# A change to a kernel

A Trainium2 kernel in Tile. Each change is traced through the code before it is run; then its result is given, and at the end why.

## The inputs

From the reference program:

~~~python
D_MODEL = 1024
BATCH = 1
SEQ = 1024
DEPTH = 2
DEC_BATCH = 1
DEC_SEQ = 1024
PAST_LEN = 128
N_EVEN = (DEPTH + 1) // 2
N_ODD = DEPTH // 2
EPS = 1e-5
D_SSD = D_MODEL
SSD_HEAD_DIM = 64
SSD_HEADS = D_SSD // SSD_HEAD_DIM
SSD_GROUPS = 2
SSD_STATE = 64
SSD_CHUNK = 128
D_CONV = 5
CONV_CH = D_SSD + 2 * SSD_GROUPS * SSD_STATE
D_ATT = D_MODEL
DA_HEAD_DIM = 64
DA_HEADS = D_ATT // (2 * DA_HEAD_DIM)
Q_BLOCK = 128
N_BUCKETS = 32
MAX_DISTANCE = 128
IN_AB = D_SSD + CONV_CH + 2 * SSD_HEADS + 4 * D_ATT
D_AB = D_SSD + D_ATT
D_S5 = D_MODEL
S5_GROUP = 16
S5_GROUPS = D_S5 // S5_GROUP
S5_STATE = 64
IN_C = 2 * D_S5
kernel_name = 'hybrid_ssd_diffattn_s5_encoder'
_first_inputs = setup_inputs
_narrow_inputs = setup_inputs
~~~

The reference program's inputs, by name, type and shape:

~~~text
x_prompt: float32 [1, 1024, 1024]
x_sample: float32 [1, 1024, 1024]
norm_w: float32 [2, 1024]
final_norm_w: float32 [1024]
rel_bias: float32 [32, 8]
w_in_ab: float32 [1, 1024, 6432]
conv_w: float32 [1, 5, 1280]
conv_b: float32 [1, 1280]
ssd_dt_bias: float32 [1, 2, 16]
ssd_A_log: float32 [1, 2, 16]
ssd_D: float32 [1, 16]
ssd_norm_w: float32 [1, 1024]
diff_lambda: float32 [1, 4, 64]
diff_subln_w: float32 [1, 128]
w_out_ab: float32 [1, 2048, 1024]
w_in_c: float32 [1, 1024, 2048]
s5_lambda_re: float32 [1, 2, 64, 64]
s5_lambda_im: float32 [1, 2, 64, 64]
s5_log_dt: float32 [1, 2, 64]
s5_B_re: float32 [1, 64, 64, 16]
s5_B_im: float32 [1, 64, 64, 16]
s5_C_re: float32 [1, 2, 64, 16, 64]
s5_C_im: float32 [1, 2, 64, 16, 64]
s5_D: float32 [1, 1024]
w_glu: float32 [1, 1024, 1024]
b_glu: float32 [1, 1024]
w_out_c: float32 [1, 1024, 1024]
~~~

## The kernel

This version passes the check below. Parts that the changes do not touch are left out, as marked.

~~~python
import math
from contextlib import ExitStack, contextmanager
import numpy as np
import concourse.bass as bass
import concourse.bacc as bacc
import concourse.tile as tile
from concourse import mybir
from concourse.bass_utils import run_bass_kernel_spmd
from concourse.masks import make_identity
F32 = mybir.dt.float32
F32R = mybir.dt.float32r
BF16 = mybir.dt.bfloat16
I32 = mybir.dt.int32
AF = mybir.ActivationFunctionType
AL = mybir.AluOpType
AX = mybir.AxisListType
PSUM = bass.MemoryType.PSUM
# ... lines 18 to 23 left out
EPS = 1e-5
VPRIO = 1000000
EVD, EVS, EVG = 5, 6, 8
SLATE = 400
EB, ACOMB = 4, 2
HFAST = True
# ... lines 30 to 36 stand in the diff
def bucket_onehot():
    rel = np.arange(-1023, 1024)
    n = np.abs(rel)
    b = np.where(n < 8, n, 7 + sum((n >= e).astype(np.int64) for e in BUCKET_EDGES))
    b = b + np.where(rel > 0, 16, 0)
    oh = np.zeros((32, TOPL), np.float32)
    oh[b, np.arange(2047)] = 1.0
    return oh
class Kern:
# ... lines 46 to 57 left out
    def nm(self, p):
        self.n += 1
        return f"{p}_{self.n}"
    def dt_(self, shape, name, dt=F32):
        return self.dram.tile(shape, dt, tag=name, name=name)
    def ct(self, shape, name, dt=F32):
        return self.const.tile(shape, dt, tag=name, name=name)
    def psq(self):
        return self.ps.tile([128, 512], F32, tag="q", name=self.nm("q"), bufs=3)
    def psv(self):
        return self.ps.tile([128, 512], F32, tag="pv", name=self.nm("pv"), bufs=1)
    def pst(self):
        return self.ps.tile([128, 512], F32, tag="tr", name=self.nm("tr"), bufs=2)
# ... lines 71 to 85 left out
    def dma(self, out, in_):
        self.nc.sync.dma_start(out=out, in_=in_)
    def mm(self, out, l, r, start, stop):
        self.nc.tensor.matmul(out, lhsT=l, rhs=r, start=start, stop=stop)
    def tt(self, out, a, b, op, eng=None):
        (eng or self.nc.vector).tensor_tensor(out=out, in0=a, in1=b, op=op)
# ... lines 92 to 98 left out
    def act(self, out, in_, func=AF.Copy, **kw):
        self.nc.scalar.activation(out=out, in_=in_, func=func, **kw)
    def tp(self, out, in_, n=128):
        self.nc.tensor.transpose(out, in_, self.ident[:n, :n])
    C4 = dict(ab=2, E=3, G=2, x=2, y=4)
    def c4(self, sp, tag, shape=(128, 1024)):
# ... lines 105 to 110 left out
    def rsqrt(self, pool, src, n, mul, add, extra=None, tag="rs", fast=False):
# ... lines 112 to 117 left out
        if extra is None:
            self.ts(x, src, mul, AL.mult, add, AL.add)
        else:
            self.stt(x, src, mul, extra, AL.mult, AL.add)
        self.ts(i_, x.bitcast(I32), 1, AL.logical_shift_right)
        self.ts(y.bitcast(I32), i_, -1, AL.mult, 0x5F3759DF, AL.add)
        if not fast:
            g = nc.gpsimd
            for _ in range(3):
# ... lines 127 to 132 left out
        for _ in range(3):
# ... lines 134 to 140 left out
    def setup(self):
        nc, i = self.nc, self.i
        self.ones = self.ct([128, 128], "ones")
        nc.gpsimd.memset(self.ones, 1.0)
        def mask(name, cm, pat, base):
            t = self.ct([128, 128], name)
# ... lines 147 to 153 left out
        self.cw = self.ct([128, 10, 5], "cw")
        with nc.allow_non_contiguous_dma(reason="small"):
            for t in range(5):
                self.dma(self.cw[:, :, t], i["conv_w"][0, t].rearrange("(b p) -> p b", p=128))
            self.nw = self.ct([128, 2, 8], "nw")
            for l in range(2):
                self.dma(self.nw[:, l, :], i["norm_w"][l].rearrange("(b p) -> p b", p=128))
            self.snw = self.ct([128, 8], "snw")
            self.dma(self.snw, i["ssd_norm_w"][0].rearrange("(b p) -> p b", p=128))
            self.cb = self.ct([128, 10], "cb")
# ... lines 164 to 166 left out
        self.subw = self.ct([128, 128], "subw")
        self.dma(self.subw, i["diff_subln_w"][0:1, :].to_broadcast([128, 128]))
        self.ts(self.subw, self.subw, 0.5 * (1.0 - (0.8 - 0.6 * math.exp(0.0))), AL.mult)
        self.dtb = self.ct([128, 32], "dtb")
        self.dma(self.dtb, i["ssd_dt_bias"].rearrange("o d h -> o (d h)").to_broadcast([128, 32]))
        self.An = self.ct([128, 32], "An")
        self.dma(self.An, i["ssd_A_log"].rearrange("o d h -> o (d h)").to_broadcast([128, 32]))
        self.act(self.An, self.An, AF.Exp)
        self.ts(self.An, self.An, -1.0, AL.mult)
        self.Dk = self.ct([128, 16], "Dk")
        self.dma(self.Dk, i["ssd_D"].to_broadcast([128, 16]))
        with self.tc.tile_pool(name="lam", bufs=1) as p:
            lq = p.tile([128, 4, 64], F32, tag="lq", name="lq")
            self.dma(lq, i["diff_lambda"].rearrange("o a b -> o (a b)").to_broadcast([128, 256]))
            pr = p.tile([128, 2, 64], F32, tag="pr", name="lpr")
            self.tt(pr, lq[:, 0::2, :], lq[:, 1::2, :], AL.mult)
            sm = p.tile([128, 2], F32, tag="sm", name="lsm")
            nc.vector.reduce_sum(out=sm, in_=pr, axis=AX.X)
            self.act(sm, sm, AF.Exp)
            self.nlam = self.ct([128, 1], "nlam")
            li = 0.8 - 0.6 * math.exp(0.0)
            self.stt(self.nlam, sm[:, 1:2], -li, sm[:, 0:1], AL.add, AL.subtract)
    def setup_bias(self, pool):
# ... lines 190 to 195 left out
        for c in range(4):
            p = self.pst()
            self.mm(p[0:8, :], rb, oh[:, c * 512:(c + 1) * 512], True, True)
# ... lines 199 to 202 left out
        for h in range(8):
            t = self.dt_([128, TOPL], f"tsk{h}")
            self.dma(t, bd[h:h + 1, :].to_broadcast([128, TOPL]))
# ... lines 206 to 209 left out
    def load_w(self, w, c0, k0=0):
        hi, lo = [], []
        for k in range(8):
# ... lines 213 to 217 left out
            self.tt(l, raw, h.bitcast(F32), AL.subtract, self.nc.gpsimd)
            hi.append(h)
            lo.append(l)
        return hi, lo
    def slots(self):
        return [[None, None], [None, None]]
    def slot(self):
        return tuple(self.ap_.tile([128, 4, 512], F32R, tag="act", name=self.nm("ac"), bufs=8)
                     for _ in range(2))
    def load_half(self, sl, th, hf):
        for kq in range(2):
            a = self.slot()
            for n, part in enumerate(a):
# ... lines 231 to 237 left out
    def store_T(self, th, t, kq, hl):
        c = slice((t % 4) * 128, (t % 4) * 128 + 128)
        for n in range(2):
            self.dma(th[n, t // 4][4 * kq:4 * kq + 4, :, c].rearrange("k p t -> p k t"), hl[n].bitcast(F32))
    def store_split(self, src, th, t, kq, scale=1.0, wcol=None):
        hl = [self.ev(F32R).rearrange("p (k t) -> p k t", t=128) for _ in range(2)]
        self.tr_split2(src, hl[0], hl[1], slice(0, 128), scale, wcol, self.psv)
        self.store_T(th, t, kq, hl)
    def mm_fm(self, out, sl, w, cb, hf):
        hi, lo = w
        c = slice(cb * 128, cb * 128 + 128)
        for k in range(8):
            ah, al = sl[k // 4][hf]
            wh, wl = hi[k][:, c], lo[k][:, c]
            self.mm(out, wh, ah[:, k % 4, :], k == 0, False)
            self.mm(out, wh, al[:, k % 4, :], False, False)
            self.mm(out, wl, ah[:, k % 4, :], False, k == 7)
    def mm_tm(self, out, sl, w, t):
        hi, lo = w
# ... lines 257 to 268 left out
    def split(self, p, hi, lo, scale=1.0):
# ... lines 270 to 280 left out
    def tr_split2(self, src, hi, lo, cols, scale=1.0, wcol=None, ps=None):
# ... lines 282 to 336 left out
        pool, bufs = self.cur["ev"]
# ... lines 338 to 342 left out
    def scratch(self, s):
# ... lines 344 to 365 left out
        x1 = self.dt_([1024, 1024], f"x1{s}")
# ... lines 367 to 407 left out
                oT = x["B"] = sp.tile([128, 8, 128], F32, tag="Bt", name=self.nm("Bt"), bufs=1) if b == 8 else x["B"]
# ... lines 409 to 419 left out
    def proj_qk(self, s, sl, d):
        w = self.i["w_in_ab"][0]
        for which, c0 in (("q", Q0), ("k", K0)):
            for blk in range(2):
                ww = self.load_w(w, c0 + blk * 512)
                for cb in range(4):
                    h = blk * 4 + cb
                    for hf in range(2):
                        p = self.psd()
                        self.mm_fm(p, sl, ww, cb, hf)
                        hi, lo = self.ev(F32R), self.ev(F32R)
# ... lines 431 to 436 left out
    def proj_tm(self, s, sl, d, which, c0, nxt=None):
        w = self.i["w_in_ab"][0]
        for nb in range(2):
            ww = self.load_w(w, c0 + nb * 512)
            for t in range(8):
                p = self.psd()
                self.mm_tm(p, sl, ww, t)
                if which == "v":
                    hi, lo = self.ev(F32R), self.ev(F32R)
# ... lines 446 to 460 left out
    def ssd_dt(self, x, d, sp):
        nc = self.nc
        SH = (128, 2, 8, 16)
        def t(n, shape=SH):
            return sp.tile(list(shape), F32, tag="dt_" + n, name=self.nm(n), bufs=1)
# ... lines 466 to 472 left out
        for dr in range(2):
# ... lines 474 to 479 left out
        self.act(ef, ef, AF.Exp, scale=-1.0)
# ... lines 481 to 491 left out
        for dr in range(2):
# ... lines 493 to 505 left out
        for dr in range(2):
            self.tp(p[:, dr * 128:dr * 128 + 128], acs[:, dr].rearrange("p c h -> p (c h)"))
        self.act(aT[:, 0:256], p[:, 0:256])
        for dr in range(2):
# ... lines 510 to 514 left out
        pv = p.rearrange("p (d c h) -> p d c h", d=2, h=16)
        for dr in range(2):
# ... lines 517 to 532 left out
    def ssd(self, s, x, d, sp):
# ... lines 534 to 536 left out
        for c in range(7, 0, -1):
            xc = self.load_x(d, c, sp)
            p = self.ssd_state(x, xc, c, 1, sp)
            pv = p.rearrange("p (h e) -> p h e", e=64)
# ... lines 541 to 551 left out
        for c in range(8):
            xc = self.load_x(d, c, sp)
            ct = slice(c * 128, c * 128 + 128)
            M = []
            for g in range(2):
                hs = slice(8 * g, 8 * g + 8)
                gr = slice(64 * g, 64 * g + 64)
                AB = []
# ... lines 560 to 564 left out
                E = AB[1]
# ... lines 566 to 575 left out
                G = []
                for dr in range(2):
                    gt = self.c4(sp, "G", (128, 8, 128))
                    self.tt(gt, P[:, dr, :].unsqueeze(1).to_broadcast([128, 8, 128]),
                            B4(x["dt"][:, dr, c, hs], 128), AL.mult, nc.gpsimd)
                    G.append(gt)
                self.tt(G[0], G[0], G[1], AL.add, nc.gpsimd)
                self.tt(E, E, G[0], AL.mult)
                M.append(E)
# ... lines 585 to 592 left out
            for dr, Hs in ((0, Hf), (1, Hbc)):
# ... lines 594 to 596 left out
                for g in range(2):
                    gr = slice(64 * g, 64 * g + 64)
                    hs = slice(8 * g, 8 * g + 8)
                    yo = self.psq()
                    self.mm(yo, x["CT"][gr, ct], Hs[gr], True, True)
# ... lines 602 to 608 left out
            for g in range(2):
                yd = self.psq()
                for h in range(8):
                    self.mm(yd[:, h * 64:h * 64 + 64], M[g][:, h, :], xc[:, 8 * g + h, :], True, True)
                hs = slice(8 * g, 8 * g + 8)
                self.tt(y[:, hs], y[:, hs], yd.rearrange("p (h e) -> p h e", e=64), AL.add)
            if c < 7:
                p = self.ssd_state(x, xc, c, 0, sp)
                pv = p.rearrange("p (h e) -> p h e", e=64)
                Hn = sp.tile([128, 8, 64], F32, tag="Hf", name=self.nm("Hf"), bufs=2)
                if c == 0:
                    nc.vector.tensor_copy(out=Hn, in_=pv)
                else:
                    self.tt(Hn, Hf, B4(x["cd"][:, 0, c], 64), AL.mult)
                    self.tt(Hn, Hn, pv, AL.add)
# ... lines 624 to 632 left out
    def ssd_out(self, ys, c, yf, zt, sp):
# ... lines 634 to 637 left out
        for kq in range(2):
            hl = [sp.tile([128, 4, 128], F32R, tag="yhl", name=self.nm("yhl"), bufs=2) for _ in range(2)]
            pt = self.pst().rearrange("p (k t) -> p k t", t=128)
            for k in range(4):
                self.tp(pt[:, k, :], yf[:, (kq * 4 + k) * 128:(kq * 4 + k) * 128 + 128])
            for k in range(4):
                wc = self.snw[:, kq * 4 + k:kq * 4 + k + 1]
                self.act(hl[0][:, k, :], pt[:, k, :], AF.Copy, scale=wc)
                self.stt(hl[1][:, k, :], pt[:, k, :], wc, hl[0][:, k, :].bitcast(F32), AL.mult, AL.subtract)
            self.store_T(ys, c, kq, hl)
        yield
    def head(self, s, h, d, hp):
        nc = self.nc
        nb, hc = h // 4, slice((h % 4) * 128, (h % 4) * 128 + 128)
# ... lines 652 to 665 left out
        for half in range(2):
# ... lines 667 to 673 left out
            for blk in range(2):
                b = half * 2 + blk
                qc = slice(b * 256, b * 256 + 256)
# ... lines 677 to 689 left out
                for t2 in range(2):
                    t = b * 2 + t2
                    cq = slice(t2 * 128, t2 * 128 + 128)
                    E = []
                    st = hp.tile([128, 8], F32, tag="st", name=self.nm("st"), bufs=4)
                    for m in (1, 0):
                        e = hp.tile([128, 1024], F32, tag="e", name=self.nm("e"), bufs=EB)
                        x0 = 896 - 128 * t - w0
                        for kh in range(2):
                            sp = self.psq()
                            kc = slice(kh * 512, kh * 512 + 512)
                            self.mm(sp, Q[m][:, cq], Kt[m][:, kc], True, False)
                            self.mm(sp, Ql[:, m, cq], Kt[m][0:64, kc], False, True)
                            nc.vector.tensor_tensor_reduce(
                                out=e[:, kc], in0=sp, in1=Tb[:, x0 + kh * 512:x0 + kh * 512 + 512], op0=AL.add,
                                op1=AL.min, scale=1.0, scalar=3.0e38 if kh == 0 else st[:, m:m + 1],
                                accum_out=st[:, m:m + 1] if kh == 0 else st[:, 2 + m:3 + m])
                        self.act(e, e, AF.Exp, scale=-1.0, bias=st[:, 2 + m:3 + m],
                                 accum_out=s0[:, t:t + 1] if m == 0 else st[:, 4:5])
                        E.append(e)
                    e1, e0 = E
                    nc.vector.reciprocal(out=st[:, 5:6], in_=st[:, 4:5])
                    self.stt(st[:, 4:5], s0[:, t:t + 1], self.nlam, st[:, 5:6], AL.mult, AL.mult)
                    if t % 2 < ACOMB:
                        self.act(e1, e1, AF.Copy, scale=st[:, 4:5])
                        self.tt(e0, e0, e1, AL.add, nc.gpsimd)
                    else:
                        self.stt(e0, e1, st[:, 4:5], e0, AL.mult, AL.add)
                    for q in range(2):
                        self.tr_split(e0, q, wT["h", q], wT["l", q], cq)
                    if blk == 0 and t2 == 0:
                        self.flush()
                    yield 5.0
                pv = self.psv()
                for kt in range(8):
# ... lines 725 to 727 left out
                    self.mm(pv[:, 0:256], vh, wh, kt == 0, False)
                    self.mm(pv[:, 0:256], vh, wl, False, False)
                    self.mm(pv[:, 0:256], vl, wh, False, kt == 7)
                oT = hp.tile([128, 256], F32, tag="oT", name=self.nm("oT"), bufs=1)
                self.act(oT, pv[:, 0:256])
                po = self.psv()
                for t2 in range(2):
                    self.tp(po[:, t2 * 128:t2 * 128 + 128], oT[:, t2 * 128:t2 * 128 + 128])
                for t2 in range(2):
                    self.sumsq(po[:, t2 * 128:t2 * 128 + 128], ssq[:, blk * 2 + t2:blk * 2 + t2 + 1])
# ... lines 738 to 742 left out
    def head_out(self, ya, h, half, oall, ssq, s0, gt, hp):
# ... lines 744 to 747 left out
        self.tt(oall, oall, r.unsqueeze(2).to_broadcast([128, 4, 128]), AL.mult)
        self.tt(oall, oall, gt, AL.mult)
        yield
        py = self.psv()
# ... lines 752 to 760 left out
    def out0(self, s, d, part, x, sl1=None):
        sl = self.load_slots(d[("ys", "ya")[part]])
        if part == 1:
            ss = self.io.tile([128, 2, 8], F32, tag="oss", name=self.nm("oss"), bufs=2)
            r = [None, None]
            nxt = self.norm_rows(sl1, lambda t: d["x1", t], self.nw[:, 1, :],
                                 lambda t: r[t // 4][:, t % 4:t % 4 + 1], self.psv if s == 1 else None)
        for nb in range(2):
            c = slice(nb * 512, nb * 512 + 512)
            ww = self.load_w(self.i["w_out_ab"][0], nb * 512, part * 1024)
            for t in range(8):
# ... lines 772 to 780 left out
                self.dma(d["x1", t][:, c], o)
                self.sumsq(o, ss[:, nb, t:t + 1])
                if nb == 1:
                    if t % 4 == 3:
                        h = slice(t - 3, t + 1)
                        self.tt(ss[:, 0, h], ss[:, 0, h], ss[:, 1, h], AL.add)
                        r[t // 4] = self.rsqrt(self.io, ss[:, 0, h], 4, 1.0 / D, EPS, tag="or", fast=True)
                    if t >= 5:
                        nxt.pop(0)()
        if part == 1:
            self.queue += nxt
    def s5_setup(self, p):
# ... lines 793 to 824 stand in the diff
        self.tt(th, li, st, AL.mult)
        MG = 12582912.0
        self.ts(n, th, 1.0 / (2 * math.pi), AL.mult, MG, AL.add)
        self.ts(n, n, -MG, AL.add)
        c1 = 6.28125
        c2 = float(np.float32(int((2 * math.pi - c1) * 2 ** 21) / 2.0 ** 21))
# ... lines 831 to 835 left out
        q2, sn, cs = v(), v(), v()
# ... lines 837 to 841 left out
        poly(sn, [-1 / 39916800.0, 1 / 362880.0, -1 / 5040.0, 1 / 120.0, -1 / 6.0])
        self.stt(sn, sn, 1.0, r, AL.add, AL.mult)
        poly(cs, [-1 / 3628800.0, 1 / 40320.0, -1 / 720.0, 1 / 24.0, -0.5])
        self.ts(cs, cs, 1.0, AL.add)
        for _ in range(2):
            t2 = v()
            self.tt(t2, sn, cs, AL.mult)
# ... lines 849 to 874 stand in the diff
            self.tt(cs, sn, sn, AL.mult)
            self.ts(c8 if k_ == 2 else cs, cs, -2.0, AL.mult, 1.0, AL.add)
            self.ts(s8 if k_ == 2 else sn, t2, 2.0, AL.mult)
        den, nr, cr, ci = v(), v(), v(), v()
        self.tt(den, lr, lr, AL.mult)
        self.tt(t1, li, li, AL.mult)
        self.tt(den, den, t1, AL.add)
        nc.vector.reciprocal(out=den, in_=den)
        self.ts(nr, ar, -1.0, AL.add)
        self.tt(t1, nr, lr, AL.mult)
        self.tt(t2, ai, li, AL.mult)
        self.tt(cr, t1, t2, AL.add)
        self.tt(cr, cr, den, AL.mult)
        self.tt(t1, ai, lr, AL.mult)
        self.tt(t2, nr, li, AL.mult)
        self.tt(ci, t1, t2, AL.subtract)
# ... lines 891 to 930 stand in the diff
        nc.gpsimd.memset(Dc, 0.0)
        for j in range(4):
            nc.vector.tensor_copy(out=eye[32 * j:32 * j + 16, :], in_=self.ident[0:16, 0:16])
        with nc.allow_non_contiguous_dma(reason="small"):
            for j in range(4):
                for a in range(2):
                    g0 = 32 * a + 16 * (j % 2) + j // 2
                    src = bass.AP(tensor=i["s5_D"].tensor, offset=i["s5_D"].offset + g0 * 16, ap=[[1, 16], [32, 8]])
                    self.dma(Dc[32 * j:32 * j + 16, 8 * a:8 * a + 8], src)
        Kd = self.dt_([64, 16, 240], "Kseq")
        self.MIN = [self.dt_([128, 2, 4, 128], f"MIN{k_}") for k_ in range(16)]
# ... lines 942 to 978 stand in the diff
                for x in range(4):
                    self.tp(pp[:, x * 128:x * 128 + 128],
                            G[x // 2, x % 2][:, k_].rearrange("p t c -> p (t c)"))
                if pg % 2 == 0:
                    ms = t("ms", (128, 2, 512), bufs=2)
                self.act(ms[:, pg % 2], pp)
# ... lines 985 to 1014 stand in the diff
                    for j in range(4):
                        self.dma(kv[qi // 8, j // 2, j % 2], KA[32 * j:32 * j + 16])
        self.T = [self.dt_([16, 128, 2, 128], f"T{a}") for a in range(2)]
        for a in range(2):
            for gp in range(2):
                for tt in range(8):
                    g0 = 32 * a + 16 * gp
                    self.dma(self.T[a][:, tt * 16:tt * 16 + 16, gp, :],
                             Kd[g0:g0 + 16, :, (7 - tt) * 16:(7 - tt) * 16 + 128])
    def proj_1(self, s, d, sl):
        for blk in range(4):
            ww = self.load_w(self.i["w_in_c"][0], blk * 512)
            for t in range(8):
# ... lines 1028 to 1030 left out
                rows = slice(t * 128, t * 128 + 128)
# ... lines 1032 to 1034 left out
                    else:
                        self.silu2(p, o)
                if blk < 2:
                    self.dma(d["u", blk][rows], o)
                else:
                    self.dma(d["zc", blk - 2][rows], o)
# ... lines 1041 to 1070 stand in the diff
        for t in range(8):
            if t % 2 == 0:
                r2 = self.ev()
            r = r2[:, t % 2 * 256:t % 2 * 256 + 256]
            self.dma(r.rearrange("p (g f) -> p g f", g=2), rows[t][:, :, q * 128:q * 128 + 128])
            self.act(u[:, :, t, :], r.rearrange("p (g c) -> p g c", c=16))
        return u.rearrange("p g t c -> p g (t c)")
    def s5_turn(self, U, xs):
        for x in xs:
            p = self.pst()
            for k in range(4):
                self.tp(p[:, k * 128:k * 128 + 128], U[:, 4 * x + k, :])
            self.act(U[:, 4 * x:4 * x + 4, :].rearrange("p g x -> p (g x)"), p)
    def s5_pair(self, pg, k, U, sp):
        nc = self.nc
        mi = sp.tile([128, 4, 128], F32, tag="mi", name=self.nm("mi"), bufs=MB)
        self.dma(mi, self.MIN[pg // 2][:, pg % 2])
# ... lines 1088 to 1124 stand in the diff
        for k in range(8):
            gi = q * 8 + k
            pg = a * 16 + gi
            X = self.s5_pair(pg, k, U, sp)
            if k % 4 == 0:
                ps = [self.psq(), self.psq()]
            mo = sp.tile([128, 4, 128], F32, tag="mo", name=self.nm("mo"), bufs=MB)
            self.dma(mo, self.MOUT[pg // 4][:, pg % 4])
# ... lines 1133 to 1145 stand in the diff
                    self.act(w, ps[gp], AF.Square, scale=math.sqrt(0.044715))
                    self.stt(w, w, 1.0, ps[gp], AL.add, AL.mult)
                    self.act(w, w, AF.Tanh, scale=math.sqrt(2.0 / math.pi))
                    self.stt(hq[gp][:, :, (k - 3) * 16:(k + 1) * 16], w.rearrange("p (t f) -> p t f", t=8), 1.0,
                             ps[gp].rearrange("p (t f) -> p t f", t=8), AL.add, AL.mult)
            for f in between.pop(k, ()):
                f()
        hrow = d["h"][a].rearrange("(c t) f -> c t f", t=8)
        for gp in range(2):
            f0 = gp * 256 + q * 128
            self.dma(hrow[:, :, f0:f0 + 128], hq[gp])
        def late(gp, hf):
            kf = a * 4 + gp * 2 + q
            p = self.pst()
            for t4 in range(4):
                self.tp(p[:, t4 * 128:t4 * 128 + 128], hq[gp][:, hf * 4 + t4, :])
            hl = [self.ev(F32R), self.ev(F32R)]
            self.split(p, hl[0], hl[1], 0.5)
            for n in range(2):
# ... lines 1165 to 1174 stand in the diff
        for un in range(4):
            nxt = []
            between = {1 + i: [f] for i, f in enumerate(late)}
            if un < 3:
                between.setdefault(INK, []).append(lambda: nxt.append(self.s5_in((un + 1) // 2, (un + 1) % 2, d, sp)))
                for x in range(4):
                    between.setdefault(4 + x, []).append(lambda x=x: self.s5_turn(nxt[0], [x]))
            late = self.s5_unit(un // 2, un % 2, U, d, sp, between)
            if nxt:
                U = nxt[0]
        for f in late:
            f()
    def glu(self, s, d, big=None):
# ... lines 1188 to 1191 left out
        if big:
            sy = [[tuple(big.tile([128, 4, 512], F32R, tag="yc", name=self.nm("yc"), bufs=8) for _ in range(2))
                   for _ in range(2)] for _ in range(2)]
        late = []
        def store(y, t, nb):
            if big:
                c = slice((t % 4) * 128, (t % 4) * 128 + 128)
# ... lines 1199 to 1201 left out
        for nb in range(2):
            bg = ld()
            self.dma(bg, self.i["b_glu"][0:1, nb * 512:nb * 512 + 512].to_broadcast([128, 512]))
# ... lines 1205 to 1223 left out
    def keep(self):
        a = [self.ap_.tile([128, 4, 512], F32, tag="act", name=self.nm("kp"), bufs=8) for _ in range(5)]
        r = [t[:, j, :] for t in a for j in range(4)]
        return r[0:8], r[8:16], r[16:18]
    def out1(self, s, d, out, sl=None, keep=None):
        sl = sl or self.load_slots(d["yc"])
        rows = d["x1"].rearrange("(c t) f -> t c f", t=8)
# ... lines 1231 to 1233 left out
        for nb in range(2):
            c = slice(nb * 512, nb * 512 + 512)
            ww = self.load_w(self.i["w_out_c"][0], nb * 512)
            if nb == 1:
                for x in range(2):
                    fw.append(keep[2][x] if keep else self.ev())
                    self.dma(fw[x], self.i["final_norm_w"][x * 512:x * 512 + 512].unsqueeze(0)
                             .to_broadcast([128, 512]))
            for t in range(8):
# ... lines 1243 to 1251 left out
                else:
# ... lines 1253 to 1255 left out
                    x0 = keep[0][t] if keep else self.ev()
                    if not keep:
                        self.dma(x0, d["x2", 0][t])
                    for x, xx in ((0, x0), (1, x2)):
# ... lines 1260 to 1262 left out
    def result(g):
        while True:
# ... lines 1265 to 1269 left out
    def drain(g):
        for _ in g:
            pass
    def run(self):
# ... lines 1274 to 1290 left out
        def V(name, f, bufs=0):
# ... lines 1292 to 1317 left out
        rx = self.ct([128, 8], "rx")
# ... lines 1319 to 1328 left out
        sl0, sl1, h0, h1 = (self.slots() for _ in range(4))
        self.ident = self.ct([128, 128], "ident")
# ... lines 1331 to 1365 left out
def build(nc, names_shapes, out_shapes):
    ins = {n: nc.dram_tensor(f"in_{n}_dram", sh, F32, kind="ExternalInput").ap() for n, sh in names_shapes}
    outs = [nc.dram_tensor(f"out_{i}_dram", sh, F32, kind="ExternalOutput").ap()
            for i, sh in enumerate(out_shapes)]
# ... lines 1370 to 1382 left out
~~~

## The check

Each version is built for the chip and then run in the instruction-level simulator with its race detector on. The run must end, and the outputs must be finite and agree with the reference within bounds. A version can fail by a data race, a semaphore race, a deadlock, NaN or inf, wrong values, a read of memory that it has not written, or a refusal by the build. The simulator fills memory that was never written with NaN and refuses most reads of bytes that still belong to an earlier tile. Tile gives a tile its slot at its first write; tiles of one tag take their slots in the order in which the code first writes them, while other ready work may be reordered; a deadlock over slots is found when the kernel is built. The race detector takes semaphore waits and drains, with what follows from them, as order. Queue order serves between TensorE's matmuls and transposes, except in the row-tile case below; on another engine it does not order a compute instruction's write after an earlier compute instruction's read, whatever the distance. It also counts as data races, when nothing orders them, two engines on one PSUM bank and 32-partition quadrant, reads included; two matmuls from different row tiles of one tiling mode into one bank and quadrant; and two Pool instructions in which different Q7 cores both read or both write the same 16 partitions, the cores being counted from each operand's start partition. A wait on an engine's compute instruction covers its earlier compute instructions. Most reads of SBUF or PSUM bytes last written under another tensor's name are refused, padding included.

## Change 1, to the kernel above

~~~diff
--- before.py
+++ after.py
@@ -30,7 +30,8 @@
 WB, WR = 18, 4
 TOPL = 2048
 TENG = (0, 1)
-SENG = (0, 1, 1, 0, 0)
+MENG = (0, 1)
+SENG = (0, 0, 1, 1, 0, 0)
 MB, TB, BB, HB, XB, INK = 2, 3, 3, 3, 3, 1
 Z0, X0, DT0, Q0, K0, V0, G0 = 0, 1024, 2304, 2336, 3360, 4384, 5408
 BUCKET_EDGES = (8, 12, 16, 23, 32, 46, 64, 91)
@@ -793,32 +794,25 @@
         nc, i = self.nc, self.i
         def t(n, shape, dt=F32, bufs=1):
             return p.tile(list(shape), dt, tag="m_" + n, name=self.nm(n), bufs=bufs)
-        def by_pair(src_ps, dst):
-            for gp in range(2):
-                for dr in range(2):
-                    nc.vector.tensor_copy(
-                        out=dst[64 * gp:64 * gp + 64, dr, :].rearrange("p (a b) -> p a b", a=2),
-                        in_=src_ps[:, dr * 64:dr * 64 + 64].rearrange("p (a g b) -> p a g b", a=2, g=2)[:, :, gp, :])
         lam = {}
         for n in ("re", "im"):
             raw = t("lraw", (128, 64))
             self.dma(raw, i["s5_lambda_" + n][0].rearrange("d g p -> (d g) p"))
             pp = self.pst()
             self.tp(pp[0:64, 0:128], raw)
-            lam[n] = t("lam" + n, (128, 2, 32))
-            by_pair(pp[0:64, :], lam[n])
+            lam[n] = t("lam" + n, (128, 64))
+            for dr in range(2):
+                nc.vector.tensor_copy(out=lam[n][64 * dr:64 * dr + 64, :], in_=pp[0:64, dr * 64:dr * 64 + 64])
         lr, li = lam["re"], lam["im"]
-        ldt = t("ldt", (128, 128))
-        self.dma(ldt, i["s5_log_dt"].rearrange("o d g -> o (d g)").to_broadcast([128, 128]))
-        st = t("st", (128, 2, 32))
-        for gp in range(2):
-            r = slice(64 * gp, 64 * gp + 64)
-            self.act(st[r].rearrange("p d (a b) -> p d a b", a=2),
-                     ldt[r].rearrange("p (d a g b) -> p d a g b", d=2, a=2, g=2)[:, :, :, gp, :], AF.Exp)
+        ldt = t("ldt", (128, 64))
+        for dr in range(2):
+            self.dma(ldt[64 * dr:64 * dr + 64], i["s5_log_dt"][:, dr, :].to_broadcast([64, 64]))
+        st = t("st", (128, 64))
+        self.act(st, ldt, AF.Exp)
         k = [0]
         def v():
             k[0] += 1
-            return t(f"v{k[0]}", (128, 2, 32))
+            return t(f"v{k[0]}", (128, 64))
         mag, th, r, n = v(), v(), v(), v()
         self.tt(mag, lr, st, AL.mult)
         self.act(mag, mag, AF.Exp)
@@ -849,26 +843,35 @@
             self.tt(cs, sn, sn, AL.mult)
             self.ts(cs, cs, -2.0, AL.mult, 1.0, AL.add)
             self.ts(sn, t2, 2.0, AL.mult)
-        pw = [t("pwr", (128, 2, 32, 9)), t("pwi", (128, 2, 32, 9))]
-        nc.gpsimd.memset(pw[0][:, :, :, 0], 1.0)
-        nc.gpsimd.memset(pw[1][:, :, :, 0], 0.0)
-        ar, ai = pw[0][:, :, :, 1], pw[1][:, :, :, 1]
+        pw = [t("KA", (128, 8, 240), bufs=2).rearrange("p a b -> p (a b)")[:, 0:576].rearrange("p (g e) -> p g e", e=9)
+              for _ in range(2)]
+        nc.gpsimd.memset(pw[0][:, :, 0], 1.0)
+        nc.gpsimd.memset(pw[1][:, :, 0], 0.0)
+        ar, ai = pw[0][:, :, 1], pw[1][:, :, 1]
         self.tt(ar, mag, cs, AL.mult)
         self.tt(ai, mag, sn, AL.mult)
         t1, t2 = v(), v()
         for e in range(2, 9):
-            br, bi = pw[0][:, :, :, e - 1], pw[1][:, :, :, e - 1]
+            br, bi = pw[0][:, :, e - 1], pw[1][:, :, e - 1]
             self.tt(t1, br, ar, AL.mult)
             self.tt(t2, bi, ai, AL.mult)
-            self.tt(pw[0][:, :, :, e], t1, t2, AL.subtract)
+            self.tt(pw[0][:, :, e], t1, t2, AL.subtract)
             self.tt(t1, br, ai, AL.mult)
             self.tt(t2, bi, ar, AL.mult)
-            self.tt(pw[1][:, :, :, e], t1, t2, AL.add)
-        self.r8 = self.ct([128, 2, 32], "r8")
+            self.tt(pw[1][:, :, e], t1, t2, AL.add)
+        pwi = [t("pgr", (128, 64, 8)), t("pgi", (128, 64, 8))]
+        pwo = [t("phr", (128, 64, 9)), t("phi", (128, 64, 9))]
+        f, b = slice(0, 64), slice(64, 128)
+        for x in range(2):
+            self.act(pwi[x][f], pw[x][f, :, 7::-1])
+            self.act(pwi[x][b], pw[x][b, :, 0:8])
+            self.act(pwo[x][f], pw[x][f])
+            self.act(pwo[x][b], pw[x][b, :, ::-1])
+        self.r8 = self.ct([128, 64], "r8")
         self.tt(self.r8, mag, mag, AL.mult)
         for _ in range(2):
             self.tt(self.r8, self.r8, self.r8, AL.mult)
-        self.w8 = [self.ct([128, 2, 32], f"w8{x}") for x in range(2)]
+        self.w8 = [self.ct([128, 64], f"w8{x}") for x in range(2)]
         c8, s8 = self.w8
         for k_ in range(3):
             self.tt(t2, sn, cs, AL.mult)
@@ -891,40 +894,30 @@
         self.tt(ci, ci, den, AL.mult)
         Bt = {}
         for n in ("re", "im"):
-            Bt[n] = t("B" + n, (128, 32, 16))
-            src = i["s5_B_" + n][0].rearrange("(a g b) p c -> a g p b c", a=2, g=2)
+            Bt[n] = t("ms", (128, 2, 512), bufs=2).rearrange("p a b -> p (a b)").rearrange("p (g c) -> p g c", c=16)
             with nc.allow_non_contiguous_dma(reason="small"):
-                for a in range(2):
-                    for g in range(2):
-                        self.dma(Bt[n][64 * g:64 * g + 64, 16 * a:16 * a + 16, :], src[a, g])
+                for dr in range(2):
+                    self.dma(Bt[n][64 * dr:64 * dr + 64], i["s5_B_" + n][0].rearrange("g p c -> p g c"))
         Ct = {}
         for n in ("re", "im"):
-            Ct[n] = t("C" + n, (128, 2, 32, 16))
+            Ct[n] = t("C" + n, (128, 64, 16))
             for dr in range(2):
                 raw = t("craw", (128, 8, 64), bufs=2)
                 self.dma(raw, i["s5_C_" + n][0, dr].rearrange("(o g) c p -> (g c) o p", g=8))
                 for o in range(8):
                     pp = self.pst()
                     self.tp(pp[0:64, 0:128], raw[:, o])
-                    a, gp, b8 = o // 4, (o // 2) % 2, o % 2
-                    p0 = 16 * a + 8 * b8
-                    nc.vector.tensor_copy(out=Ct[n][64 * gp:64 * gp + 64, dr, p0:p0 + 8, :],
+                    nc.vector.tensor_copy(out=Ct[n][64 * dr:64 * dr + 64, 8 * o:8 * o + 8, :],
                                           in_=pp[0:64, 0:128].rearrange("p (g c) -> p g c", c=16))
-        bb = [t("bbr", (128, 2, 33, 16)), t("bbi", (128, 2, 33, 16))]
-        for x in range(2):
-            nc.gpsimd.memset(bb[x][:, :, 32, :], 0.0)
-        tb = t("tb", (128, 32, 16))
-        for dr in range(2):
-            crb = cr[:, dr, :].unsqueeze(2).to_broadcast([128, 32, 16])
-            cib = ci[:, dr, :].unsqueeze(2).to_broadcast([128, 32, 16])
-            o = bb[0][:, dr, 0:32, :]
-            self.tt(o, Bt["re"], crb, AL.mult)
-            self.tt(tb, Bt["im"], cib, AL.mult)
-            self.tt(o, o, tb, AL.subtract)
-            o = bb[1][:, dr, 0:32, :]
-            self.tt(o, Bt["im"], crb, AL.mult)
-            self.tt(tb, Bt["re"], cib, AL.mult)
-            self.tt(o, o, tb, AL.add)
+        bb = [t("bbr", (128, 65, 16)), t("bbi", (128, 65, 16))]
+        tb = t("tb", (128, 64, 16))
+        crb, cib = (x.unsqueeze(2).to_broadcast([128, 64, 16]) for x in (cr, ci))
+        for x, (p0, p1, op) in enumerate((("re", "im", AL.subtract), ("im", "re", AL.add))):
+            nc.gpsimd.memset(bb[x][:, 64, :], 0.0)
+            o = bb[x][:, 0:64, :]
+            self.tt(o, Bt[p0], crb, AL.mult)
+            self.tt(tb, Bt[p1], cib, AL.mult)
+            self.tt(o, o, tb, op)
         eye = t("eye", (128, 16))
         nc.gpsimd.memset(eye, 0.0)
         Dc = t("Dc", (128, 16))
@@ -942,37 +935,33 @@
         self.MOUT = [self.dt_([128, 4, 4, 128], f"MOUT{k_}") for k_ in range(8)]
         NP = 4
         for q in range(32 // NP):
-            pr = slice(q * NP, q * NP + NP)
+            g0 = 32 * (q // 4) + NP * (q % 4)
             G, Hm = {}, {}
-            for dr in range(2):
-                def pwk(x, lo, n, rev):
-                    ap = pw[x][:, dr, pr, lo:lo + n]
-                    if rev:
-                        ap = ap[:, :, ::-1]
-                    return ap.unsqueeze(3).to_broadcast([128, NP, n, 16])
-                eng = nc.vector
+            for gp in range(2):
+                pr = slice(g0 + 16 * gp, g0 + 16 * gp + NP)
+                eng = nc.gpsimd if MENG[gp] else nc.vector
                 for ri in range(2):
-                    G[dr, ri] = t(f"G{dr}{ri}", (128, NP, 8, 16))
-                    Hm[dr, ri] = t(f"H{dr}{ri}", (128, NP, 9, 16))
-                tg = t(f"tg{dr}", (128, NP, 9, 16))
-                bbv = [bb[x][:, dr, pr, :].unsqueeze(2).to_broadcast([128, NP, 8, 16]) for x in range(2)]
-                pk = [pwk(x, 0, 8, dr == 0) for x in range(2)]
+                    G[gp, ri] = t(f"G{gp}{ri}", (128, NP, 8, 16))
+                    Hm[gp, ri] = t(f"H{gp}{ri}", (128, NP, 9, 16))
+                tg = t(f"tg{gp}", (128, NP, 9, 16))
+                bbv = [bb[x][:, pr, :].unsqueeze(2).to_broadcast([128, NP, 8, 16]) for x in range(2)]
+                pk = [pwi[x][:, pr, :].unsqueeze(3).to_broadcast([128, NP, 8, 16]) for x in range(2)]
                 g_ = tg[:, :, 0:8, :]
-                self.tt(G[dr, 0], bbv[0], pk[0], AL.mult, eng)
+                self.tt(G[gp, 0], bbv[0], pk[0], AL.mult, eng)
                 self.tt(g_, bbv[1], pk[1], AL.mult, eng)
-                self.tt(G[dr, 0], G[dr, 0], g_, AL.subtract, eng)
-                self.tt(G[dr, 1], bbv[0], pk[1], AL.mult, eng)
+                self.tt(G[gp, 0], G[gp, 0], g_, AL.subtract, eng)
+                self.tt(G[gp, 1], bbv[0], pk[1], AL.mult, eng)
                 self.tt(g_, bbv[1], pk[0], AL.mult, eng)
-                self.tt(G[dr, 1], G[dr, 1], g_, AL.add, eng)
-                cv = [Ct[n][:, dr, pr, :].unsqueeze(2).to_broadcast([128, NP, 9, 16]) for n in ("re", "im")]
-                pk = [pwk(x, 0, 9, dr == 1) for x in range(2)]
-                self.tt(Hm[dr, 0], cv[0], pk[0], AL.mult, eng)
+                self.tt(G[gp, 1], G[gp, 1], g_, AL.add, eng)
+                cv = [Ct[n][:, pr, :].unsqueeze(2).to_broadcast([128, NP, 9, 16]) for n in ("re", "im")]
+                pk = [pwo[x][:, pr, :].unsqueeze(3).to_broadcast([128, NP, 9, 16]) for x in range(2)]
+                self.tt(Hm[gp, 0], cv[0], pk[0], AL.mult, eng)
                 self.tt(tg, cv[1], pk[1], AL.mult, eng)
-                self.tt(Hm[dr, 0], Hm[dr, 0], tg, AL.subtract, eng)
-                self.tt(Hm[dr, 1], cv[0], pk[1], AL.mult, eng)
+                self.tt(Hm[gp, 0], Hm[gp, 0], tg, AL.subtract, eng)
+                self.tt(Hm[gp, 1], cv[0], pk[1], AL.mult, eng)
                 self.tt(tg, cv[1], pk[0], AL.mult, eng)
-                self.tt(Hm[dr, 1], Hm[dr, 1], tg, AL.add, eng)
-                self.nc.scalar.mul(out=Hm[dr, 1], in_=Hm[dr, 1], mul=-1.0)
+                self.tt(Hm[gp, 1], Hm[gp, 1], tg, AL.add, eng)
+                self.nc.scalar.mul(out=Hm[gp, 1], in_=Hm[gp, 1], mul=-1.0)
             for k_ in range(NP):
                 pg = q * NP + k_
                 pp = self.pst()
@@ -985,30 +974,31 @@
                 if pg % 2 == 1:
                     self.dma(self.MIN[pg // 2].rearrange("p g a b -> p (g a b)"), ms.rearrange("p g a -> p (g a)"))
             for x in range(4):
-                dr, ri = x // 2, x % 2
-                hv = Hm[dr, ri][:, :, 1:9, :] if dr == 0 else Hm[dr, ri][:, :, 0:8, :]
-                self.dma(self.MOUT[q][:, :, x, :], hv.rearrange("p k a b -> p k (a b)"))
+                for dr in range(2):
+                    r = slice(64 * dr, 64 * dr + 64)
+                    self.dma(self.MOUT[q][r, :, x, :],
+                             Hm[x // 2, x % 2][r, :, 1 - dr:9 - dr, :].rearrange("p k a b -> p k (a b)"))
             yield 8.0
             for qq in range(NP // 2):
-                pk_ = self.pst()
-                for j in range(4):
-                    k_, gp = 2 * qq + j // 2, j % 2
-                    rr = slice(64 * gp, 64 * gp + 64)
-                    for dr in range(2):
+                pk_ = [self.pst(), self.psq()]
+                for dr in range(2):
+                    rr = slice(64 * dr, 64 * dr + 64)
+                    for j in range(4):
+                        k_, gp = 2 * qq + j // 2, j % 2
+                        g = g0 + 16 * gp + k_
                         for ri in range(2):
-                            hv = Hm[dr, ri][rr, k_, 0:8, :] if dr == 0 else Hm[dr, ri][rr, k_, 1:9, :]
-                            lv = bb[ri][rr, dr, q * NP + k_:q * NP + k_ + 2, :]
-                            self.mm(pk_[32 * j:32 * j + 32, dr * 128:dr * 128 + 128],
-                                    lv.rearrange("p a b -> p (a b)"), hv.rearrange("p a b -> p (a b)"),
+                            self.mm(pk_[dr][32 * j:32 * j + 32, 0:128],
+                                    bb[ri][rr, g:g + 2, :].rearrange("p a b -> p (a b)"),
+                                    Hm[gp, ri][rr, k_, dr:8 + dr, :].rearrange("p a b -> p (a b)"),
                                     ri == 0, ri == 1)
                 qi = q * (NP // 2) + qq
                 if qi % 8 == 0:
                     KA = t("KA", (128, 8, 240), bufs=2)
                 KS = KA[:, qi % 8]
-                self.act(KS[:, 0:128], pk_[:, 128:256])
-                self.act(KS[:, 128:240], pk_[:, 16:128])
+                self.act(KS[:, 0:128], pk_[1][:, 0:128])
+                self.act(KS[:, 128:240], pk_[0][:, 16:128])
                 m = KS[:, 112:128]
-                self.tt(m, pk_[:, 0:16], m, AL.add)
+                self.tt(m, pk_[0][:, 0:16], m, AL.add)
                 self.stt(m, eye, Dc[:, qi:qi + 1], m, AL.mult, AL.add)
                 if qi % 8 == 7:
                     kv = Kd.rearrange("(a g q j) c x -> a j g c q x", a=2, g=2, q=8)
@@ -1041,30 +1031,28 @@
                 self.tick()
     def s5_turns(self, p):
         self.TAB = self.dt_([128, 32, 2, 2, 128], "TAB")
-        for dr in range(2):
-            for a in range(4):
-                pr = slice(8 * a, 8 * a + 8)
-                eng = TENG[dr] and self.nc.gpsimd or self.nc.vector
-                tab = p.tile([128, 2, 8, 128], F32, tag=f"tab{dr}", name=self.nm("tab"), bufs=2)
-                tmp = p.tile([128, 2, 8, 64], F32, tag=f"tmp{dr}", name=self.nm("tmp"), bufs=1)
-                T = tab if dr == 0 else tab[:, :, :, ::-1]
-                for x in range(2):
-                    self.act(T[:, x, :, 0], self.w8[x][:, dr, pr])
-                n = 1
-                while n < 128:
-                    wr, wi = (T[:, x, :, n - 1].unsqueeze(2).to_broadcast([128, 8, n]) for x in range(2))
-                    br, bi = T[:, 0, :, 0:n], T[:, 1, :, 0:n]
-                    u, v = tmp[:, 0, :, 0:n], tmp[:, 1, :, 0:n]
-                    orr, oi = T[:, 0, :, n:2 * n], T[:, 1, :, n:2 * n]
-                    self.tt(u, bi, wi, AL.mult, eng)
-                    self.tt(orr, br, wr, AL.mult, eng)
-                    self.tt(orr, orr, u, AL.subtract, eng)
-                    self.tt(v, bi, wr, AL.mult, eng)
-                    self.tt(oi, br, wi, AL.mult, eng)
-                    self.tt(oi, oi, v, AL.add, eng)
-                    n *= 2
-                for x in range(2):
-                    self.dma(self.TAB[:, pr, x, dr, :], tab[:, x])
+        for g8 in range(8):
+            eng = self.nc.gpsimd if TENG[g8 % 2] else self.nc.vector
+            T = p.tile([128, 2, 8, 128], F32, tag=f"tab{g8 % 2}", name=self.nm("tab"), bufs=2)
+            tmp = p.tile([128, 2, 8, 64], F32, tag=f"tmp{g8 % 2}", name=self.nm("tmp"), bufs=1)
+            for x in range(2):
+                self.act(T[:, x, :, 0], self.w8[x][:, 8 * g8:8 * g8 + 8])
+            n = 1
+            while n < 128:
+                wr, wi = (T[:, x, :, n - 1].unsqueeze(2).to_broadcast([128, 8, n]) for x in range(2))
+                br, bi = T[:, 0, :, 0:n], T[:, 1, :, 0:n]
+                u, v = tmp[:, 0, :, 0:n], tmp[:, 1, :, 0:n]
+                orr, oi = T[:, 0, :, n:2 * n], T[:, 1, :, n:2 * n]
+                self.tt(u, bi, wi, AL.mult, eng)
+                self.tt(orr, br, wr, AL.mult, eng)
+                self.tt(orr, orr, u, AL.subtract, eng)
+                self.tt(v, bi, wr, AL.mult, eng)
+                self.tt(oi, br, wi, AL.mult, eng)
+                self.tt(oi, oi, v, AL.add, eng)
+                n *= 2
+            p0 = 16 * (g8 // 4) + 8 * (g8 % 2)
+            for x in range(2):
+                self.dma(self.TAB[:, p0:p0 + 8, x, (g8 // 2) % 2, :], T[:, x])
     def s5_in(self, a, q, d, sp):
         u = sp.tile([128, 16, 8, 16], F32, tag="u", name=self.nm("u"), bufs=2)
         rows = d["u", a].rearrange("(c t) (g f) -> t c g f", t=8, g=2)
@@ -1088,37 +1076,35 @@
         tab = sp.tile([128, 2, 2, 128], F32, tag="tab", name=self.nm("tab"), bufs=TB)
         self.dma(tab, self.TAB[:, pg])
         p = self.pst()
-        for gp in range(2):
-            for x in range(4):
-                self.mm(p[64 * gp:64 * gp + 64, x * 128:x * 128 + 128], mi[:, x, 64 * gp:64 * gp + 64],
-                        U[:, 8 * gp + k, :], True, True)
+        for x in range(4):
+            self.mm(p[:, x * 128:x * 128 + 128], mi[:, x, :], U[:, 8 * (x // 2) + k, :], True, True)
         b = sp.tile([128, 2, 2, 128], F32, tag="b", name=self.nm("b"), bufs=BB)
         m = sp.tile([128, 2, 2, 128], F32, tag="m", name=self.nm("m"), bufs=BB)
         cs, sn = (tab[:, x].unsqueeze(2).to_broadcast([128, 2, 2, 128]) for x in range(2))
         G, E = nc.gpsimd, SENG
         e = lambda i: G if E[i] else None
-        if E[0]:
-            self.act(b.rearrange("p d r c -> p (d r c)"), p)
-            pv = b
-        else:
-            pv = p.rearrange("p (d r c) -> p d r c", d=2, r=2)
-        self.tt(m, pv, sn, AL.mult, e(0))
-        self.tt(b, pv, cs, AL.mult, e(0))
-        self.tt(b[:, :, 0], b[:, :, 0], m[:, :, 1], AL.add, e(1))
-        self.tt(b[:, :, 1], b[:, :, 1], m[:, :, 0], AL.subtract, e(1))
-        for dr in range(2):
-            r8 = self.r8[:, dr, pg:pg + 1].to_broadcast([128, 128])
+        pv = p.rearrange("p (x c) -> p x c", c=128)
+        bv = b.rearrange("p g r c -> p (g r) c")
+        self.act(bv[0:64], pv[0:64])
+        self.act(bv[64:128], pv[64:128, :, ::-1])
+        self.tt(m, b, sn, AL.mult, e(0))
+        self.tt(b, b, cs, AL.mult, e(1))
+        self.tt(b[:, :, 0], b[:, :, 0], m[:, :, 1], AL.add, e(2))
+        self.tt(b[:, :, 1], b[:, :, 1], m[:, :, 0], AL.subtract, e(2))
+        for gp in range(2):
+            g = 32 * (pg // 16) + 16 * gp + pg % 16
+            r8 = self.r8[:, g:g + 1].to_broadcast([128, 128])
             for x in range(2):
-                o, i = m[:, dr, x], b[:, dr, x]
-                if dr == 1:
-                    o, i = o[:, ::-1], i[:, ::-1]
-                nc.vector.tensor_tensor_scan(out=o, data0=r8, data1=i, initial=0.0, op0=AL.mult, op1=AL.add)
+                nc.vector.tensor_tensor_scan(out=m[:, gp, x], data0=r8, data1=b[:, gp, x], initial=0.0,
+                                             op0=AL.mult, op1=AL.add)
+        self.tt(b, m, sn, AL.mult, e(3))
+        self.tt(m, m, cs, AL.mult, e(4))
+        self.tt(m[:, :, 0], m[:, :, 0], b[:, :, 1], AL.subtract, e(5))
+        self.tt(m[:, :, 1], m[:, :, 1], b[:, :, 0], AL.add, e(5))
         X = self.X[pg % len(self.X)]
-        self.tt(b, m, sn, AL.mult, e(2))
-        self.tt(m, m, cs, AL.mult, e(3))
-        x0, x1 = (X[:, x, 1:257].rearrange("p (d c) -> p d c", d=2) for x in range(2))
-        self.tt(x0, m[:, :, 0], b[:, :, 1], AL.subtract, e(4))
-        self.tt(x1, m[:, :, 1], b[:, :, 0], AL.add, e(4))
+        mv, Xv = (t.rearrange("p g r c -> p (g r) c") for t in (m, X))
+        self.act(Xv[0:64, :, 1:128], mv[0:64, :, 0:127])
+        self.act(Xv[64:128, :, 0:127], mv[64:128, :, 126::-1])
         return X
     def s5_unit(self, a, q, U, d, sp, between):
         hq = [sp.tile([128, 8, 128], F32, tag="hq", name=self.nm("hq"), bufs=HB) for _ in range(2)]
@@ -1133,13 +1119,10 @@
             tm = sp.tile([128, 2, 128], F32, tag="tm", name=self.nm("tm"), bufs=MB)
             self.dma(tm, self.T[a][gi])
             for gp in range(2):
-                rr = slice(64 * gp, 64 * gp + 64)
                 o = ps[gp].rearrange("p (t k c) -> p k t c", t=8, k=4)[:, k % 4]
                 self.mm(o, U[:, 8 * gp + k, :], tm[:, gp, :], True, False)
-                for dr in range(2):
-                    for ri in range(2):
-                        self.mm(o, X[rr, ri, 130 * dr:130 * dr + 128], mo[rr, 2 * dr + ri, :], False,
-                                dr == 1 and ri == 1)
+                for ri in range(2):
+                    self.mm(o, X[:, gp, ri, :], mo[:, 2 * gp + ri, :], False, ri == 1)
             if k % 4 == 3:
                 for gp in range(2):
                     w = self.ev()
@@ -1165,10 +1148,10 @@
                 self.dma(d["hg"][n, hf][kf], hl[n].bitcast(F32))
         return [lambda gp=gp, hf=hf: late(gp, hf) for gp in range(2) for hf in range(2)]
     def s5(self, d, sp):
-        self.X = [sp.tile([128, 2, 258], F32, tag=f"X{x}", name=self.nm("X"), bufs=1) for x in range(XB)]
+        self.X = [sp.tile([128, 2, 2, 128], F32, tag=f"X{x}", name=self.nm("X"), bufs=1) for x in range(XB)]
         for X in self.X:
-            for x in range(2):
-                self.nc.gpsimd.memset(X[:, :, 257 * x:257 * x + 1], 0.0)
+            self.nc.gpsimd.memset(X[0:64, :, :, 0], 0.0)
+            self.nc.gpsimd.memset(X[64:128, :, :, 127], 0.0)
         U = self.s5_in(0, 0, d, sp)
         self.s5_turn(U, range(4))
         late = []
~~~

### Trace

1. Hunks in order.
- Constants: `MENG = (0, 1)` is new; `SENG` has six entries.
- `s5_setup` head: partitions become (dr, state); `lam`, `ldt`, `st`, `v()` become [128,64].
- `pw` becomes two views of tag `m_KA` (bufs=2); new `pwi`, `pwo` via reversed `act` copies; `r8`, `w8` [128,64].
- `Bt` becomes two views of tag `m_ms` (bufs=2); `Ct` [128,64,16]; `bb` [128,65,16].
- G/Hm loop: indexed by gp, gp=1 on GpSimd.
- MOUT DMAs per dr half; `pk_ = [pst(), psq()]`, one bank per dr.
- `s5_turns`: eight g8 blocks, no reversal.
- `s5_pair`: full-width matmuls, reversed copies, `X` written by ScalarE.
- `s5_unit`: two K=128 matmuls per gp; `s5`: `X` [128,2,2,128], new memsets.

2. Can the shared tags deadlock? `m_KA`: `pw[0]`, `pw[1]` take both slots. Their last readers are the `pwi`/`pwo` copies and the `ar`/`ai` reads for `nr`, `cr`, `ci`, none of which needs a later KA tile. KA at qi=0 and qi=8 then finds released slots. `m_ms`: both `Bt` tiles are last read in the `bb` loop; `ms` at pg=0 needs `G`, which needs `bb`, so release comes first. Sizes: 576 ≤ 1920 floats, 1024 = 64×16. Every KA byte sent out is rewritten by `KS[:, 0:128]` and `KS[:, 128:240]`. No cycle.

3. Space: `pwi`+`pwo` add 8704 B per partition; the old `pw` (4608 B) and `B` tiles (4096 B) go, `tb` grows 2048 B, `X` goes from 2064 to 2048 B. Growth is small and the total is not printed.

4. GpSimd operands. G/Hm for gp=1: all operands start at partition 0 on 128 partitions in SBUF. With `SENG = (0,0,1,1,0,0)`, e(2) and e(3) go to Pool and read `b`, `m`, `tab`, all SBUF; PSUM `p` is read only by `self.act`. The memsets `X[0:64,...,0]` and `X[64:128,...,127]`: counted from each start partition, both use cores 0-3, but they write partitions 0-63 and 64-127, which are disjoint. No shared 16 partitions.

5. PSUM `pk_`: does the row-tile rule bite? dr=0 uses rows 0-63 into the `tr` tile, dr=1 rows 64-127 into the `q` tile; two live tiles, two banks. Each j writes quadrant j, with start at ri=0 and stop at ri=1. Reads cover `pk_[1][:,0:128]`, `pk_[0][:,16:128]`, `pk_[0][:,0:16]`, all written. ScalarE and VectorE on `pk_[0]` are ordered through `m`, and Tile serialises one tensor's bank. Across qq a reused slot is written after the release of its readers. `bb[..., g:g+2]` reaches 64 at g=63, the memset column. What else holds `q` slots across the `yield` is left out.

6. K values. q=0,qq=0: j=0..3 gives g=0,16,1,17, matching `Dc`'s `g0 = 32a+16(j%2)+j//2` with step 2 per qi. q=5: g0=36, qq=1, j=0 gives g=38; qi=11 gives 32+6=38. `pwo` forward is power e, backward 8-e; `Hm[..., 0:8]` for dr=0 and `1:9` for dr=1 equal the old slices.

7. MIN and MOUT. `G[x//2, x%2]` is now (gp, ri); transposed it is [(t c), (dr, state)]. `mi[:, x, :]` against `U[:, 8*(x//2)+k, :]` yields partitions (dr, state), columns chunk. `pwi` forward `7::-1` is 7..0, backward 0..7, as before. MOUT takes `1:9` for dr=0, `0:8` for dr=1; x=2gp+ri matches `mo[:, 2*gp+ri, :]`. pg=q·4+k_ maps to group 32(pg//16)+pg%16: pg=21 gives q=5, k_=1, 37 either way.

8. TAB. g8=0: p0=0, gp=0; g8=2: groups 16-23, p0=0, gp=1; g8=5: groups 40-47, p0=24, gp=0, and pg=24 means group 40; g8=7: p0=24, gp=1, groups 56-63. All eight (p0, gp) cells are written. `tab[:, x]` is [128, gp, c], broadcast over r.

9. Scan. For partitions 64-127, `bv` holds index j = chunk 127-j. The table is unreversed, T[j] = w^(j+1), which is what the old reversed table gave in scan order. After the scan, `mv[64:128][j]` is the state including chunks ≥ 127-j.

10. What should `X` hold? Old layout: columns 1..128 forward, 129..256 backward in chunk order. Forward read `X[0:128]`: chunk c gets state c-1, zero at 0. Backward read `X[130:258]`: chunk c gets column 130+c, which is state[c+1], zero at c=127.
New forward: `Xv[0:64,:,1:128] = mv[0:64,:,0:127]`, state c-1. It agrees.
New backward: `Xv[64:128,:,0:127] = mv[64:128,:,126::-1]`, 127 elements. X[c] = mv[126-c], chunk 127-(126-c) = c+1. c=0 gets chunk 1; c=126 gets mv[0], chunk 127; c=127 is the memset zero. It agrees with the old shift.

11. Are all `X` bytes written? Forward column 0 and backward column 127 come from the memsets and are never overwritten; the rest comes from the two copies before `mm` reads `X[:, gp, ri, :]`. The rewrite at pg+3 follows the matmul reads under Tile's tracking.

12. In-place order in `s5_pair`: `m = b*sn` then `b = b*cs`, both on VectorE, a write after a read that Tile tracks. `b = m*sn` on Pool comes before `m = m*cs` on VectorE; Tile places the cross-engine wait. The rotation signs match the removed lines: real = m0·cs − m1·sn, imaginary = m1·cs + m0·sn.

13. Accumulation in `ps[gp]`. Per k: one start matmul, then two, closing at ri=1, all on full 128 rows. The start at k+1 clears the bank's bits after group k has ended, and data stays; the Trainium skill, "PSUM — Partial Sum Buffer", says a first matmul clears bits only. `p` in `s5_pair` takes four single matmuls on disjoint columns.

14. Operand legality. Reversed inputs on ScalarE are new: `7::-1`, `::-1`, `126::-1`, and a reversed PSUM read. The old code reversed a ScalarE output and VectorE operands; the Trainium skill does not say whether a negative ScalarE input step is refused. Each range stays inside its row. `(g r)` merges are contiguous. The `Bt` DMA has 64×64 runs of 64 B, 256 per engine if spread on 16. The `ldt` DMA broadcasts a [1,64] row over 64 partitions. Two-input VectorE ops start at partition 0 throughout; `tensor_copy` from partition 0 to 64 has the old form, 64 partitions. The scan's `i` shadowing is gone and unused.

15. Weighing. Index maps, shifts and slot order all close. The riskiest new access is the reversed backward copy into `Xv[64:128,:,0:127]`, closed by step 10 together with `memset(X[64:128,:,:,127], 0.0)`. Residual risks are a builder refusal of a reversed or merged view, SBUF space, and `q` slot pressure in unprinted interleaving. The version is expected to pass.

Verdict before the run: it passes the check (chance of passing: 77 in 100).

### Result

The version passed the check.

## Why change 1 passed

A near version failed with a data race:

~~~text
PsumBankConflict: PSUM bank conflict (core 0): PE WRITE(tr_769_4769) and the earlier PE WRITE(tr_769_4769) both use PSUM bank 5, partitions 0-31, and nothing orders them: the earlier instruction is PE instruction #493 and engine PE is only synchronized with PE instructions through #489. PSUM collision: two Tensor Engine matmuls from different row tiles (stationary operands at SBUF partitions 0 and 64, tiling mode 64x32) write the same PSUM bank quadrant (partitions 0-31 and 0-31) without ordering. The PE array runs different row tiles of one tiling mode concurrently; on trn2 this is NRT error 1004 (PSUM_COLLISION) at 4 or more fp32 columns per matmul and silently wrong sums at 1-2 columns.
[cut]
~~~

From that version to this one:

~~~diff
--- before.py
+++ after.py
@@ -981,5 +981,5 @@
             yield 8.0
             for qq in range(NP // 2):
-                pk_ = self.pst()
+                pk_ = [self.pst(), self.psq()]
                 for dr in range(2):
                     rr = slice(64 * dr, 64 * dr + 64)
@@ -988,5 +988,5 @@
                         g = g0 + 16 * gp + k_
                         for ri in range(2):
-                            self.mm(pk_[32 * j:32 * j + 32, dr * 128:dr * 128 + 128],
+                            self.mm(pk_[dr][32 * j:32 * j + 32, 0:128],
                                     bb[ri][rr, g:g + 2, :].rearrange("p a b -> p (a b)"),
                                     Hm[gp, ri][rr, k_, dr:8 + dr, :].rearrange("p a b -> p (a b)"),
@@ -996,8 +996,8 @@
                     KA = t("KA", (128, 8, 240), bufs=2)
                 KS = KA[:, qi % 8]
-                self.act(KS[:, 0:128], pk_[:, 128:256])
-                self.act(KS[:, 128:240], pk_[:, 16:128])
+                self.act(KS[:, 0:128], pk_[1][:, 0:128])
+                self.act(KS[:, 128:240], pk_[0][:, 16:128])
                 m = KS[:, 112:128]
-                self.tt(m, pk_[:, 0:16], m, AL.add)
+                self.tt(m, pk_[0][:, 0:16], m, AL.add)
                 self.stt(m, eye, Dc[:, qi:qi + 1], m, AL.mult, AL.add)
                 if qi % 8 == 7:
~~~

The change moves the direction `dr` onto the partition halves, so the kernel-building matmuls take their stationary operand `bb[ri][rr, g:g + 2, :]` from partitions 0-63 for dr=0 and 64-127 for dr=1. Both directions write the same quadrant `32 * j:32 * j + 32`. In the kernel before the change the row half followed `gp = j % 2`, so each quadrant was written from one row tile only; that protected the single `pk_ = self.pst()`.

The line that keeps it right is `pk_ = [self.pst(), self.psq()]` with `pk_[dr][32 * j:32 * j + 32, 0:128]`: one tile, hence one bank, per row tile, and the three reads follow to `pk_[0]` and `pk_[1]`.

The near version kept one `tr` tile and separated directions only by columns, `dr * 128:dr * 128 + 128`. Its message names two PE writes to `tr_769_4769`, bank 5, partitions 0-31, stationary operands at partitions 0 and 64, tiling mode 64x32: likely j=0 of dr=0 against j=0 of dr=1.

The rule stands in the message and in the Trainium skill, "PSUM — Partial Sum Buffer": different row tiles of one tiling mode may not write one bank and quadrant unsynchronised, and on trn2 that gives error 1004 or wrong sums. The two agree. The passing version on a chip: not run.

The trace in hindsight. The forecast was right. Step 5 decided it: "two live tiles, two banks", one per row tile. Step 15 ranked the reversed copy into `Xv[64:128,:,0:127]` as the riskiest access; the near version's run points to `pk_` instead. Two statements in the trace are false, and neither changes the forecast. Step 5 says that ScalarE and VectorE on `pk_[0]` are ordered through `m`, but `m = KS[:, 112:128]` is written by the copy from `pk_[1]`, while the ScalarE read of `pk_[0]` writes `KS[:, 128:240]`; only Tile's serialising of the bank, which step 5 also names, orders the two reads of `pk_[0]`. Step 14 says that the old code reversed a ScalarE output, but in the printed lines that write is `T[:, x, :, 0]`, one column of a reversed view, with no negative step. Step 3 skipped the space total and step 5 left the other holders of `q` slots to left-out lines; step 14 left reversed ScalarE inputs open. The result settles that the build found space, found no slot deadlock and accepted the reversed and merged views; their behaviour on a chip is not run.

To carry over. When a change moves an index onto the partition halves of matmul operands, list for each PSUM quadrant which row tiles now write it; two row tiles of one tiling mode on one quadrant need separate PSUM banks, as the two PSUM tiles give here, or a wait or an explicit drain between them, since separate columns of one bank do not suffice.
